# A change to a kernel

A Trainium2 kernel in raw Bass. Each change is traced through the code before it is run; then its result is given, and at the end why.

## The inputs

From the reference program:

~~~python
D_MODEL = 1024
BATCH = 1
SEQ = 512
DEPTH = 2
DEC_BATCH = 8
DEC_SEQ = 8
PAST_LEN = 1024
PAGE_SIZE = 128
N_A_LAYERS = DEPTH // 2
N_B_LAYERS = DEPTH - N_A_LAYERS
D_RNN = D_MODEL
N_LRU_BLOCKS = 8
LRU_BLOCK = D_RNN // N_LRU_BLOCKS
CONV_WIDTH = 4
LRU_C = 8.0
N_HEADS = 8
HEAD_DIM = D_MODEL // (2 * N_HEADS)
V_DIM = 2 * HEAD_DIM
D_FF = 2816
ROPE_THETA = 10000.0
Q_BLOCK = 128
NORM_EPS = 1e-6
N_ADA = 9
kernel_name = "yoco_hawk_diff_attn_macaron_adaln"
~~~

The reference program's inputs, by name, type and shape:

~~~text
x_prompt: float32 [1, 512, 1024]
x_sample: float32 [8, 8, 1024]
c_prompt: float32 [1, 1024]
c_sample: float32 [8, 1024]
state_conv: float32 [1, 8, 3, 1024]
state_h: float32 [1, 8, 1024]
cache_k: float32 [80, 128, 8, 2, 64]
cache_v: float32 [80, 128, 8, 128]
page_table: int32 [8, 8]
ada_w: float32 [2, 1024, 9216]
ada_b: float32 [2, 9216]
norm_g: float32 [2, 3, 1024]
ffn_w_gu: float32 [2, 2, 1024, 5632]
ffn_w_d: float32 [2, 2, 2816, 1024]
a_w_in: float32 [1, 1024, 2048]
a_conv_w: float32 [1, 4, 1024]
a_conv_b: float32 [1, 1024]
a_w_rg: float32 [1, 8, 128, 128]
a_b_rg: float32 [1, 1024]
a_w_ig: float32 [1, 8, 128, 128]
a_b_ig: float32 [1, 1024]
a_lambda: float32 [1, 1024]
a_w_out: float32 [1, 1024, 1024]
kv_ada_w: float32 [1024, 2048]
kv_ada_b: float32 [2048]
kv_norm_g: float32 [1024]
w_kv: float32 [1024, 2048]
b_w_q: float32 [1, 1024, 1024]
b_lambda: float32 [1, 4, 64]
b_subln_g: float32 [1, 128]
b_w_o: float32 [1, 1024, 1024]
final_g: float32 [1024]
~~~

## The kernel

This version passes the check below. Parts that the changes do not touch are left out, as marked.

~~~python
from contextlib import ExitStack
import math
import numpy as np
import concourse.bass as bass
from concourse import mybir
F32 = mybir.dt.float32
F32R = mybir.dt.float32r
I32 = mybir.dt.int32
ALU = mybir.AluOpType
ACT = mybir.ActivationFunctionType
AXX = mybir.AxisListType.X
P = 128
D_MODEL = 1024
SEQ = 512
DEC_BATCH = 8
DEC_SEQ = 8
PAST_LEN = 1024
PAGE = 128
N_HEADS = 8
HEAD_DIM = 64
# ... lines 21 to 27 left out
KT = D_MODEL // P
FT = D_FF // P
S_TOK = DEC_BATCH * DEC_SEQ
T = SEQ + S_TOK
TH = T // 2
PB = SEQ - TH
NC_ = 1 + DEC_BATCH
N_PAGES = PAST_LEN // PAGE
# ... lines 36 to 38 left out
TC = TPAD - PADS
TCH = TC // 2
S0 = SEQ + PADS
UNIT = 8 * 256
# ... lines 43 to 51 stand in the diff
N_MOD_TILES = 2 * ADA_TILES + 2 * KT
CONST = {}
_at = 0
for _name, _n in (("ident", P), ("ones", P), ("cond", KT * NC_), ("ada_b", N_MOD_TILES), ("norm_g", 6 * KT),
# ... lines 56 to 71 left out
CREDITS = {"k_out0": 16, "k_out1": 16, "v_out0": 16, "v_out1": 16, "w_done": 2, "w_lo": 2, "s0_free": 2,
           "s1_free": 2,
           "res_tmp": 1, "h_lo": 2,
           "rg_conv": NCV, "rg_scan": 2 * NSC, "rg_gate": NGA, "gates_done": 2, "rope_done": 2, "v_turned": 1,
           "v_ready": 2, "p_ready": 1, "att_ready": 2, "tp_done": 1, "attT_ready": 1, "pv_done": 8, "o_evac": 1,
           "nmx_ready": 1, "kg_done": 2, "ss_full": 1, "sp_ready": 1, "c_ready": 1, "at_done": 1,
           "at_ready": 1, "pvs_done": 1, "os_picked": 1, "os_evac": 1}
def trunk(nc, consts, xT, page_table, ada_w, w_gu, w_d8, w_d6, w_in, w_gate, w_out, w_kv, w_q, w_o, k_cache, v_cache,
          yT, conv_out, h_out, kT_out, v_prompt, v_sample):
    plan = []
    count = {"u": 0, "norm": 0, "stat": 1, "h": 0, "res": 0, "rope": 0}
    def stage(kind, units=0, **more):
        plan.append({"kind": kind, "units": units, **count, **more})
        count["u"] += units
    def norm(**more):
# ... lines 87 to 96 left out
        norm(sh=tile0 + 8 * chunk0, sc=tile0 + 8 * chunk0 + 8, g=CONST["norm_g"][0] + 8 * (3 * layer + 2 * which))
        first = 0
        for c, tiles in enumerate(CHUNKS):
            stage("up", tiles, src=w_gu[2 * layer + which], row=first)
# ... lines 101 to 106 left out
        norm(sh=tile0, sc=tile0 + 8, g=g)
# ... lines 108 to 114 left out
    stage("kv", 8, src=w_kv, row=0)
    count["rope"] += 8
    ffn(1, 0)
    mixer_norm(L1_TILE0 + 24, CONST["norm_g"][0] + 8 * 4)
    stage("q", 4, src=w_q, row=0)
    count["rope"] += 8
    stage("attention")
    count["h"] += 8
    down(src=w_o, k=8, sums=True, last=False, loaded=2, gate=(L1_TILE0 + 40, 1.0))
    ffn(1, 1)
    stage("final")
# ... lines 126 to 131 stand in the diff
        cst = sb("cst", [P, N_CONST])
        x = sb("x", [P, KT, T])
        raw = [sb(f"raw{j}", [P, UNIT]) for j in range(2)]
        w_hi = [sb("w_hi0", [P, 8, 256], F32R)]
        w_lo = [sb("w_lo0", [P, 8, 256], F32R)]
        mods = sb("mods", [P, N_MOD_TILES, NC_])
# ... lines 138 to 140 left out
        sg = [sb(f"sg{j}", [P, T]) for j in range(2)]
# ... lines 142 to 162 left out
        sums = [small[:, 168:170], small[:, 170:172]]
# ... lines 164 to 207 left out
        R = region
        hh_hi, hh_lo, h_hi, h_lo = R["hh_hi"], R["hh_lo"], R["h_hi"], R["h_lo"]
# ... lines 210 to 226 left out
        ps = ctx.enter_context(nc.psum_tensor("ps", [P, 8, 512], F32))
# ... lines 228 to 241 left out
        sems = {}
# ... lines 243 to 246 left out
        for name in ("cst_in", "x_in", "pt_in", "cond_ready", "setup_done", "setup_exp", "setup_step", "raw_full0",
                     "raw_full1", "w_hi", "out0_full", "ada_full", "pro_full", "ada_done", "ada_rows", "ada_evac",
                     "cst_late", "gate_ready", "c_zero", "os_rows", "rg_gelu", "ada_turned", "sq_full", "sq_sum",
                     "sq_last", "half_full", "res_half", "sums_full", "rstd_ready", "ln_ready", "mod_ready", "norm_t",
                     "norm_hi", "norm_lo", "norm_sv", "norm_sx", "norm_shi", "norm_s", "hh_free", "y_ready", "out_y",
                     "h_hi", "gw_full0", "gw_full1", "rope_swap", "rope_t2",
                     "kh_full0", "kh_full1", "vh_full0", "vh_full1", "sc_full", "masked",
# ... lines 254 to 259 stand in the diff
        def count(name, n):
            return n + CREDITS.get(name, 0)
        def credit(eng, *names):
# ... lines 263 to 266 left out
        def _(sp):
            credit(sp, "k_out0", "k_out1", "v_out0", "v_out1")
            sp.dma_start(cst[:, 0:LATE], consts[:, 0:LATE]).then_inc(sems["cst_in"], 16)
            sp.dma_start(x[:, :, :], xT).then_inc(sems["x_in"], 16)
# ... lines 271 to 276 stand in the diff
                for t in range(GROUP):
                    sp.dma_start(tile[:, t, :, :].rearrange("p k n -> p (k n)"), ada_w[GROUP * g + t])\
                        .then_inc(sems[full], 16)
            def unit_load(src, row, u, j):
                sp.wait_ge(sems["w_lo"], u - 1 + CREDITS["w_lo"])
                sp.dma_start(raw[j][:, 0:src.shape[-1]], src[row]).then_inc(sems[f"raw_full{j}"], 16)
                if u == 1:
                    sp.dma_start(cst[:, LATE:N_CONST], consts[:, LATE:N_CONST]).then_inc(sems["cst_late"], 16)
                    sp.dma_start(pt_sb[:, :], page_table).then_inc(sems["pt_in"], 16)
                if u in GROUP_LOADS:
# ... lines 287 to 298 left out
            def v_load(b, p):
                page = page_of(b, p, v_cache)
                if b:
                    sp.wait_ge(sems["v_used"], N_PAGES * (b - 1) + p + 1)
                sp.dma_start(vr[p][:, :], v_cache[bass.ds(page, 1)].rearrange("o p n -> p (o n)"))\
                    .then_inc(sems[f"v_full{p}"], 16)
            def head_load(h):
                j = h % 2
                if h >= 2:
                    sp.wait_ge(sems["pv_done"], 4 * (h - 1) + CREDITS["pv_done"])
                sp.dma_start(kh[j][:, :], kT_out[h, :, 0:SEQ]).then_inc(sems[f"kh_full{j}"], 16)
                sp.dma_start(vh[j][:, :, :], v_prompt[h]).then_inc(sems[f"vh_full{j}"], 16)
            for s in plan:
                u0 = s["u"]
                if s["units"]:
                    for i in range(s.get("loaded", 0) // 2, s["units"] // 2):
                        for j in range(2):
# ... lines 316 to 322 stand in the diff
                                for r in range(2):
                                    sp.wait_ge(sems[f"k_out{r}"], 16 * 4 + CREDITS[f"k_out{r}"])
                                    sp.wait_ge(sems[f"v_out{r}"], 16 * 8 + CREDITS[f"v_out{r}"])
                                sp.dma_start(ks[:, :, :], kT_out[:, :, SEQ:T].rearrange("h p s -> p h s"))\
                                    .then_inc(sems["s_small"], 16)
                                sp.dma_start(vs[:, :, :], v_sample.rearrange("h s e -> s h e"))\
                                    .then_inc(sems["s_small"], 16)
                            if s["kind"] == "rglru":
                                sp.wait_ge(sems["gates_done"], 2 * i + j - 1 + CREDITS["gates_done"])
                                sp.dma_start(gw[j], w_gate[2 * i + j]).then_inc(sems[f"gw_full{j}"], 16)
                if s["kind"] == "attention":
# ... lines 334 to 343 stand in the diff
                                k_load(n + 2, g)
                        if n == 2:
                            for j in range(2):
                                unit_load(w_o, j, u0 + j, j)
                        if n + 1 < DEC_BATCH:
                            for p in range(N_PAGES):
                                v_load(n + 1, p)
                        if n + 2 < N_HEADS:
                            head_load(n + 2)
                if s["kind"] == "kv":
                    sp.wait_ge(sems["rg_conv"], NCV * KT + CREDITS["rg_conv"])
                    sp.wait_ge(sems["rg_scan"], NSC * KT + CREDITS["rg_scan"])
# ... lines 356 to 366 left out
        def _(pe):
            credit(pe, "os_picked", "w_done", "gates_done", "v_turned", "tp_done", "pv_done", "kg_done",
                   "ss_full", "at_done", "pvs_done")
            def ada_burst(g):
                tile, full, use = (ada_pro, "pro_full", 1) if g == 1 else (ada, "ada_full", max(g, 1))
                pe.wait_ge(sems[full], 16 * GROUP * use)
                if g >= 2:
                    pe.wait_ge(sems["ada_evac"], g - 1)
                for k in range(KT):
                    for t in range(GROUP):
                        mm = pe.matmul(ps[32 * t:32 * t + 32, 4 + g % 2, 0:256], act_c[:, k, :], tile[:, t, k, :],
                                       start=(k == 0), stop=(k == KT - 1))
                mm.then_inc(sems["ada_done"], 1)
            def ada_turn(g):
                pe.wait_ge(sems["ada_rows"], g + 1)
                for t in range(2):
                    at = 256 + GROUP * NC_ * t
                    mm = pe.matmul(ps[:, 4 + g % 2, at:at + GROUP * NC_], ada_row[g % 2][:, P * t:P * t + P],
                                   c("fold"), start=True, stop=True)
                mm.then_inc(sems["ada_turned"], 1)
            def tile_products(j, half_tile, rhs_hi, rhs_lo, s, k_tiles, ready, first, done):
                for k in range(k_tiles):
                    if ready:
                        pe.wait_ge(sems[ready], first + k + 1 + CREDITS[ready])
                    whi = w_hi[j][:, k, P * half_tile:P * half_tile + P]
                    wlo = w_lo[j][:, k, P * half_tile:P * half_tile + P]
                    for n in range(2):
                        for r in (rhs_hi, rhs_lo):
                            pe.matmul(ps[:, 2 * s + n, 0:TH], whi, r[:, k, TH * n:TH * n + TH],
                                      start=(k == 0 and r is rhs_hi), stop=False)
                    for n in range(2):
# ... lines 398 to 414 stand in the diff
                    for k in range(KT):
                        pe.wait_ge(sems["norm_lo"], 16 * norm + 8 * n + k + 1)
                        end = n == 1 and k == KT - 1
                        for t in range(2):
# ... lines 419 to 432 stand in the diff
                tile_products(j, 0, h_hi, h_lo, 0, kt, None, 0, "out0_full")
                pe.wait_ge(sems["s1_free"], u + CREDITS["s1_free"])
# ... lines 435 to 445 stand in the diff
                pe.wait_ge(sems["s1_free"], u + CREDITS["s1_free"])
                for k in range(KT):
                    pe.wait_ge(sems["h_lo"], first + k + 1 + CREDITS["h_lo"])
                    for t in range(2):
                        for n in range(2):
                            mm = part(j, t, n, k, h_hi, h_lo, KT)
                        if k == KT - 1:
                            mm.then_inc(sems["w_done" if t else "out0_full"], 1)
            def products_by_half(j, first):
                for n in range(2):
                    if n == 1:
                        pe.wait_ge(sems["ss_lo"], 1)
                    for k in range(KT):
                        if n == 0:
                            pe.wait_ge(sems["h_lo"], first + k + 1 + CREDITS["h_lo"])
                        whi, wlo = w_hi[j][:, k, 0:P], w_lo[j][:, k, 0:P]
                        for w, r in ((whi, h_hi), (whi, h_lo), (wlo, h_hi)):
                            mm = pe.matmul(ps[:, n, 0:TH], w, r[:, k, TH * n:TH * n + TH],
                                           start=(k == 0 and w is whi and r is h_hi), stop=(k == KT - 1 and w is wlo))
                mm.then_inc(sems["out0_full"], 1)
            def unit(u, j, rhs_hi, rhs_lo, k_tiles, ready, first, between=None, by_half=False):
                pe.wait_ge(sems["w_lo"], u + 1 + CREDITS["w_lo"])
                pe.wait_ge(sems["s0_free"], u + CREDITS["s0_free"])
# ... lines 469 to 471 left out
                    tile_products(j, 0, rhs_hi, rhs_lo, 0, k_tiles, ready if j == 0 else None, first, "out0_full")
# ... lines 473 to 476 left out
                pe.wait_ge(sems["s1_free"], u + CREDITS["s1_free"])
                tile_products(j, 1, rhs_hi, rhs_lo, 1, k_tiles, None, 0, "w_done")
# ... lines 479 to 484 left out
            def last_sums(st, n):
                pe.wait_ge(sems["sq_last"], 2 * st + n + 1)
                pe.matmul(ps[:, 6 + n, 0:TH], ones, sg[1][:, TH * n:TH * n + TH], start=False, stop=True)\
                    .then_inc(sems["sums_full"], 1)
            def turn_v(u, m):
                pe.wait_ge(sems["s1_free"], u + 1 + CREDITS["s1_free"])
# ... lines 491 to 502 left out
            for s in plan:
                u0, norm = s["u"], s["norm"] - 1
                sums = s["stat"] - 1
                if s["kind"] == "rglru":
                    def gates(n, j, i):
                        if n == 0:
                            pe.wait_ge(sems["ada_evac"], BURSTS[u0] + 1)
# ... lines 510 to 512 left out
                        for g in range(2):
                            for q in range(2):
                                mm = pe.matmul(ps[:, 4 + 2 * g + q, 0:TCH], gw[j][:, P * g:P * g + P],
                                               xc[j][:, TCH * q:TCH * q + TCH], start=True, stop=True)
                        mm.then_inc(sems["gates_done"], 1)
                    first_unit(u0, 0, norm, sums)
                    for i in range(0, KT // 2 - 1):
                        for j in range(2):
                            unit(u0 + 2 * i + j + 1, 1 - j, hh_hi, hh_lo, KT, None, 0,
                                 between=lambda: gates(2 * i + j, j, i))
                    unit(u0 + KT - 1, 1, hh_hi, hh_lo, KT, None, 0, between=lambda: gates(KT - 2, 0, KT // 2 - 1))
                    gates(KT - 1, 1, KT // 2 - 1)
                if s["kind"] in ("up", "kv", "q"):
# ... lines 526 to 534 stand in the diff
                            pe.wait_ge(sems["s1_free"], u + CREDITS["s1_free"])
                            turn_v(u - 1, m - 1)
                            for k in range(KT):
                                for t in range(2):
                                    for n in range(2):
                                        mm = part(j, t, n, k, hh_hi, hh_lo, KT)
                                    if k == KT - 1 and t == 0:
                                        mm.then_inc(sems["out0_full"], 1)
                                mm.then_inc(sems["w_done" if k == KT - 1 else "hh_free"], 1)
                        else:
                            unit(u, j, hh_hi, hh_lo, KT, None, 0,
                                 between=(lambda: turn_v(u - 1, m - 1)) if s["kind"] == "kv" else None)
                if s["kind"] == "down":
                    h_all = s["h"]
                    for m in range(s["units"]):
                        kt = s["k"]
# ... lines 551 to 558 left out
                if s["kind"] == "attention":
                    def scores(i, j, t):
                        n = P * (i + 1)
                        pe.wait_ge(sems["p_ready"], t + CREDITS["p_ready"])
                        for m in range(2):
                            rows = slice(64 * m, 64 * m + 64)
                            mm = pe.matmul(ps[:, 4 + m, 0:n], oT[rows, t // 4, P * i:P * i + P], kh[j][rows, 0:n],
                                           start=True, stop=True)
                        mm.then_inc(sems["sc_full"], 1)
                    def turn(n, i, t, more):
# ... lines 569 to 572 left out
                        for b in range(i + 1):
                            mm = pe.transpose(ps[:, 6, P * b:P * b + P], att[:, P * b:P * b + P], ident)
# ... lines 575 to 611 left out
                    def page_outputs(b, g):
                        if g == 0:
                            pe.wait_ge(sems["at_ready"], b + 1 + CREDITS["at_ready"])
                        for p in range(4 * g, 4 * g + 4):
                            pe.wait_ge(sems[f"v_full{p}"], 16 * b + 16)
                            for q in range(4):
                                mm = pe.matmul(ps[32 * q:32 * q + 16, 2, 0:256],
# ... lines 619 to 621 left out
                        if g == 1:
                            for q in range(4):
                                at = PAST_LEN // 2 + 16 * q
                                mm = pe.matmul(ps[32 * q:32 * q + 16, 2, 0:256], aT[0:S_TOK, at:at + 16],
# ... lines 626 to 628 left out
                    def pick(b):
                        pe.wait_ge(sems["os_rows"], b + 1)
                        picks = ident.rearrange("p (q c) -> p q c", c=32)
                        for t in range(2):
                            mm = pe.matmul(ps[:, 3, 0:S_TOK].rearrange("p (q h s) -> p q h s", q=4, h=2)[:, :, t, :],
# ... lines 634 to 645 left out
                    def round_(n, j, more):
                        for i in range(4):
# ... lines 648 to 659 left out
                            if t + 1 < 4 * N_HEADS:
                                scores_ahead(t + 1)
                            turn(n, i, t, more)
# ... lines 663 to 669 stand in the diff
                        page_scores(0, g)
                    new_scores(0, 0)
                    scores_ahead(0)
# ... lines 673 to 679 left out
        def _(act):
            credit(act, "rg_gate", "p_ready", "attT_ready", "sp_ready", "at_ready")
            def split_unit(u, j):
                act.wait_ge(sems[f"raw_full{j}"], 16 * (u[0] + 1))
# ... lines 684 to 689 stand in the diff
            act.wait_ge(sems["c_zero"], 1)
            act.activation(act_c[:, :, 0:NC_], c("cond").rearrange("p (k n) -> p k n", n=NC_), ACT.Silu)\
               .then_inc(sems["cond_ready"], 1)
# ... lines 693 to 696 left out
            def ada_rows(g):
                act.wait_ge(sems["ada_done"], g + 1)
                act.activation(ada_row[g % 2], ps[:, 4 + g % 2, 0:256], ACT.Copy).then_inc(sems["ada_rows"], 1)
            def square(st, k):
                act.wait_ge(sems["sq_sum"], 8 * st + k)
                act.activation(sg[k % 2][:, :], x[:, k, :], ACT.Square).then_inc(sems["sq_full"], 1)
            def square_half(st, n):
                act.wait_ge(sems["sq_sum"], 8 * st + KT - 1)
                cols = slice(TH * n, TH * n + TH)
                act.activation(sg[1][:, cols], x[:, KT - 1, cols], ACT.Square).then_inc(sems["sq_last"], 1)
            def statistics(st, n):
                act.wait_ge(sems["sums_full"], 2 * st + n + 1)
                cols = rstd[:, TH * n:TH * n + TH]
# ... lines 710 to 713 left out
            def norm_hi(s, n, k):
                i = 8 * n + k
                cols = slice(TH * n, SEQ if n else TH)
                act.wait_ge(sems["norm_t"], 16 * s["norm"] + i + 1)
                act.activation(hh_hi[:, k, cols], ring[i % 4][:, 0:cols.stop - cols.start], ACT.Identity,
                               bias=mods[:, s["sh"] + k, 0:1]).then_inc(sems["norm_hi"], 1)
            def norm_first(s, sums, freed):
                act.wait_ge(sems["ada_evac"], s["sh"] // 8 + 1)
                for k in range(KT):
                    if freed and k < KT - 1:
                        act.wait_ge(sems["hh_free"], k + 1)
                    elif freed:
                        act.wait_ge(sems["w_done"], s["u"] + CREDITS["w_done"])
# ... lines 727 to 739 stand in the diff
            for k in range(KT - 1):
                square(0, k)
            for n in range(2):
# ... lines 743 to 746 left out
            for g in range(2):
                ada_rows(g)
            split_unit((0, 0), 0)
            for at, s in enumerate(plan):
                u0, h0 = s["u"], s["h"]
                if s["kind"] == "norm":
# ... lines 753 to 759 stand in the diff
                if s["kind"] == "up":
                    if s["rope"] == 8 and s["row"] == 0:
# ... lines 762 to 768 stand in the diff
                            act.wait_ge(sems["out0_full"], u + 1)
                            act.wait_ge(sems["s1_free"], u - 1 + CREDITS["s1_free"])
                            act.activation(halves(sg[j][:, :]), slot(0), ACT.Silu).then_inc(sems["s0_free"], 1)
                            if u in BURSTS and u not in firsts:
                                ada_rows(BURSTS[u])
                            act.wait_ge(sems["s1_free"], u + 1 + CREDITS["s1_free"])
                            act.activation(h_hi[:, 2 * i + j, :], hf[j][:, :], ACT.Copy).then_inc(sems["h_hi"], 1)
                if s["kind"] == "down":
                    if "loaded" in s:
                        act.wait_ge(sems["v_used"], N_PAGES * DEC_BATCH)
                    def squares(u, k):
                        act.wait_ge(sems["s0_free"], u + 1 + CREDITS["s0_free"])
                        square(s["stat"], k)
                        if k < KT - 2:
                            act.wait_ge(sems["s1_free"], u + 1 + CREDITS["s1_free"])
# ... lines 784 to 798 left out
                        act.wait_ge(sems["s1_free"], u0 + s["units"] + CREDITS["s1_free"])
# ... lines 800 to 805 left out
                        act.wait_ge(sems["out0_full"], u + 1)
# ... lines 807 to 810 left out
                           .then_inc(sems["s0_free"], 1)
                    def square_y(n):
                        u = u0 + n
                        act.wait_ge(sems["w_done"], u + 1 + CREDITS["w_done"])
                        act.wait_ge(sems["s1_free"], u + CREDITS["s1_free"])
# ... lines 816 to 841 left out
                        act.activation(h_hi[:, n, :], hf[j][:, :], ACT.Copy).then_inc(sems["h_hi"], 1)
# ... lines 843 to 888 left out
                                act.wait_ge(sems["w_done"], u + 1 + CREDITS["w_done"])
                                act.wait_ge(sems["v_turned"], 2 * i + j + CREDITS["v_turned"])
                                act.activation(halves(vraw[:, :]), slot(1), ACT.Copy).then_inc(sems["s1_free"], 1)
# ... lines 892 to 940 left out
                        act.activation(h_hi[:, h, 0:SEQ], oT[:, h, 0:SEQ], ACT.Copy).then_inc(sems["h_hi"], 1)
# ... lines 942 to 972 left out
        def _(dve):
# ... lines 974 to 1046 left out
            def split_unit(u, j):
                dve.wait_ge(sems["w_hi"], u + 1)
                dve.wait_ge(sems["w_done"], u - 1 + CREDITS["w_done"])
                dve.tensor_tensor(w_lo[j][:, :, :].rearrange("p k n -> p (k n)"), raw[j][:, :],
                                  w_hi[j][:, :, :].rearrange("p k n -> p (k n)").bitcast(F32),
                                  ALU.subtract).then_inc(sems["w_lo"], 1)
            def ada_bias(g):
                dve.wait_ge(sems["ada_turned"], g + 1)
                turned = ps[:, 4 + g % 2, 256:256 + 8 * NC_].rearrange("p (t q n) -> p q t n", t=2, q=GROUP)
                bias = c("ada_b")[:, 8 * g:8 * g + 8].rearrange("p (q t) -> p q t", t=2)
                dve.tensor_tensor(mods[:, 8 * g:8 * g + 8, :].rearrange("p (q t) n -> p q t n", t=2), turned,
                                  bias.unsqueeze(3).to_broadcast([P, GROUP, 2, NC_]),
                                  ALU.add).then_inc(sems["ada_evac"], 1)
# ... lines 1060 to 1066 left out
                dve.wait_ge(sems["ada_evac"], s["sc"] // 8 + 1)
# ... lines 1068 to 1072 left out
            def norm_gain(s, n, k):
                i = 8 * n + k
                cols = slice(TH * n, SEQ if n else TH)
                dve.scalar_tensor_tensor(ring[i % 4][:, 0:cols.stop - cols.start], x[:, k, cols], mod_a[:, k, 0:1],
                                         rstd[:, cols], ALU.mult, ALU.mult).then_inc(sems["norm_t"], 1)
            def norm_low(s, n, k):
                i = 8 * n + k
                cols = slice(TH * n, SEQ if n else TH)
                dve.wait_ge(sems["norm_hi"], 16 * s["norm"] + i + 1)
                dve.scalar_tensor_tensor(hh_lo[:, k, cols], ring[i % 4][:, 0:cols.stop - cols.start],
                                         mods[:, s["sh"] + k, 0:1], hh_hi[:, k, cols].bitcast(F32), ALU.add,
                                         ALU.subtract).then_inc(sems["norm_lo"], 1)
            def after_kv(s):
                return s["norm"] and plan[plan.index(s) - 1]["kind"] == "kv"
            def norm_first(s):
# ... lines 1088 to 1098 stand in the diff
                by_kb = s_mod.rearrange("p (k b c) -> p k b c", k=KT, b=DEC_BATCH)
                dve.wait_ge(sems["rstd_ready"], 2 * s["stat"])
                dve.tensor_tensor(by_k, x[:, :, SEQ:T], rstd[:, SEQ:T].unsqueeze(1).to_broadcast([P, KT, S_TOK]),
                                  ALU.mult).then_inc(sems["norm_sv"], 1)
                dve.wait_ge(sems["norm_sv"], 2 * norm + 1)
                dve.tensor_tensor(by_kb, by_kb, mod_a[:, :, 1:NC_].unsqueeze(3).to_broadcast(
                    [P, KT, DEC_BATCH, DEC_SEQ]), ALU.mult).then_inc(sems["norm_sv"], 1)
                dve.wait_ge(sems["norm_sv"], 2 * norm + 2)
                dve.tensor_tensor(by_kb, by_kb, mods[:, sh:sh + 8, 1:NC_].unsqueeze(3).to_broadcast(
                    [P, KT, DEC_BATCH, DEC_SEQ]), ALU.add).then_inc(sems["norm_sx"], 1)
                norm_gain(s, 1, 0)
                norm_gain(s, 1, 1)
                dve.wait_ge(sems["norm_sx"], norm + 1)
                dve.wait_ge(sems["norm_shi"], norm + 1)
                dve.tensor_tensor(hh_lo[:, :, SEQ:T], by_k, hh_hi[:, :, SEQ:T].bitcast(F32), ALU.subtract)\
                   .then_inc(sems["norm_s"], 1)
                norm_low(s, 1, 0)
# ... lines 1116 to 1121 stand in the diff
                add_square(0, k)
            for g in range(2):
                ada_bias(g)
            modulation(plan[0])
            split_unit(0, 0)
            def residual(u, k, t, res, half=None):
                if half:
                    dve.wait_ge(sems["half_full"], half)
                    dve.scalar_tensor_tensor(x[:, k, 0:TH], ps[:, 2 * t, 0:TH], mod_g[:, k, 0:1], x[:, k, 0:TH],
                                             ALU.mult, ALU.add).then_inc(sems["res_half"], 1)
                    dve.wait_ge(sems["w_done"], u + 1 + CREDITS["w_done"])
                else:
                    dve.wait_ge(sems["w_done" if t else "out0_full"], count("w_done" if t else "out0_full", u + 1))
# ... lines 1135 to 1138 left out
                dve.wait_ge(sems["s0_free" if t else "s1_free"], count("s0_free" if t else "s1_free", u + t))
# ... lines 1140 to 1144 left out
                   .then_inc(sems["s1_free" if t else "s0_free"], 1)
            def rope(u, t, r, scale, out, swap, a, b):
                dve.wait_ge(sems["w_done" if t else "out0_full"], count("w_done" if t else "out0_full", u + 1))
                dve.wait_ge(sems["rope_swap"], r + 1)
                dve.scalar_tensor_tensor(halves(a[:, :]), slot(t), scale, halves(c("cos")), ALU.mult, ALU.mult)\
                   .then_inc(sems["s1_free" if t else "s0_free"], 1)
# ... lines 1151 to 1160 left out
            gates_set = 0
            for at, s in enumerate(plan):
                u0, h0 = s["u"], s["h"]
# ... lines 1164 to 1170 stand in the diff
                        dve.wait_ge(sems["rstd_ready"], 2 * s["stat"] - 1 + n)
                        for k in range(KT):
# ... lines 1173 to 1179 stand in the diff
                            dve.wait_ge(sems["w_done"], u + 1 + CREDITS["w_done"])
                            dve.wait_ge(sems["s0_free"], u + 1 + CREDITS["s0_free"])
                            dve.wait_ge(sems["h_lo"], h - 1 + CREDITS["h_lo"])
                            dve.tensor_tensor(halves(hf[j][:, :]), halves(sg[j][:, :]), slot(1), ALU.mult)\
                               .then_inc(sems["s1_free"], 1)
                            if u in BURSTS:
                                ada_bias(BURSTS[u])
                if s["kind"] == "down":
                    if "loaded" in s:
                        dve.wait_ge(sems["v_used"], N_PAGES * DEC_BATCH)
                    if s["gate"]:
                        tile, half = s["gate"]
                        dve.wait_ge(sems["ada_evac"], tile // 8 + 1)
# ... lines 1193 to 1220 left out
                        dve.wait_ge(sems["s0_free"], u + 1 + CREDITS["s0_free"])
# ... lines 1222 to 1249 left out
                                                 ALU.mult).then_inc(sems["s1_free"], 1)
                        dve.wait_ge(sems["s1_free"], u + 1 + CREDITS["s1_free"])
# ... lines 1252 to 1278 left out
                        dve.wait_ge(sems["h_lo"], h0 + n - 1 + CREDITS["h_lo"])
# ... lines 1280 to 1329 left out
                if s["kind"] == "attention":
# ... lines 1331 to 1422 left out
                       .then_inc(sems["ss_n"], 1)
                    dve.wait_ge(sems["ss_hi"], 1)
                    dve.tensor_tensor(h_lo[:, :, SEQ:T], samples, h_hi[:, :, SEQ:T].bitcast(F32), ALU.subtract)\
                       .then_inc(sems["ss_lo"], 1)
# ... lines 1427 to 1444 stand in the diff
                    pool.wait_ge(sems["rope_done"], 2 * N_HEADS + CREDITS["rope_done"])
                    for b in range(0, DEC_BATCH):
                        pool.wait_ge(sems["ss_full"], b + CREDITS["ss_full"])
                        for m in range(2):
# ... lines 1449 to 1455 left out
                        pool.wait_ge(sems["h_hi"], h0 + h + 1)
                        pool.tensor_tensor(h_lo[:, h, 0:SEQ], oT[:, h, 0:SEQ], h_hi[:, h, 0:SEQ].bitcast(F32),
                                           ALU.subtract).then_inc(sems["h_lo"], 1)
def constants():
    out = {"ident": np.eye(P), "ones": np.ones((P, P)),
           "causal": np.where(np.arange(P)[None] <= np.arange(P)[:, None], 0, NEG)}
    half = HEAD_DIM // 2
# ... lines 1463 to 1467 left out
    row = np.arange(P)
# ... lines 1469 to 1476 left out
def kernel(**inputs):
# ... lines 1478 to 1483 left out
    def units(w):
        k, n = w.shape
        return np.ascontiguousarray(w.reshape(k // P, P, n // 256, 256).transpose(2, 1, 0, 3)).reshape(n // 256, P, -1)
    def paired(wa, wb):
        k, n = wa.shape
        both = np.stack([w.reshape(k // P, P, n // P, P) for w in (wa, wb)], axis=3)
# ... lines 1490 to 1547 left out
~~~

## The check

Each version is built for the chip and then run in the instruction-level simulator with its race detector on. The run must end, and the outputs must be finite and agree with the reference within bounds. A version can fail by a data race, a semaphore race, a deadlock, NaN or inf, wrong values, a read of memory that it has not written, or a refusal by the build. The simulator fills memory that was never written with NaN and refuses most reads of bytes that still belong to an earlier tile.

## Change 1, to the kernel above

~~~diff
--- before.py
+++ after.py
@@ -43,9 +43,10 @@
 CHUNKS = (8, 8, 6)
 STRIP_ORDER = (0, 2, 4, 6, 1, 3, 5, 7)
 GROUP = 4
-BURST_UNITS = (3, 8, 13, 18, 23, 34, 46, 55, 61, 67, 73, 80, 88, 95, 100, 104, 109, 122)
+BURST_UNITS = (3, 8, 13, 18, 23, 34, 46, 55, 61, 67, 73, 80, 88, 95, 100, 104, 122, 130)
 BURSTS = {u: g + 2 for g, u in enumerate(BURST_UNITS)}
-GROUP_LOADS = {(1 if g == 2 else 46 if g == 8 else BURST_UNITS[g - 3] + 4): g for g in range(2, 20)}
+GROUP_LOADS = {(1 if g == 2 else 46 if g == 8 else 128 if g == 19 else BURST_UNITS[g - 3] + 4): g
+               for g in range(2, 20)}
 ADA_TILES = N_ADA * KT
 KV_TILE0 = ADA_TILES
 L1_TILE0 = ADA_TILES + 2 * KT
@@ -126,6 +127,8 @@
     assert N_MOD_TILES == 8 * (2 + len(BURSTS))
     u_out = next(s["u"] + s["units"] for s in plan if s["kind"] == "rglru")
     firsts = {s["u"] for s in plan if s["kind"] == "norm"}
+    pairs = {u: i for i, u in enumerate(s["u"] for s in plan if s["kind"] == "up" and s["row"] == 0)}
+    h_out_o = next(s["h"] for s in plan if "loaded" in s)
     with ExitStack() as ctx:
         def sb(name, shape, dt=F32, where=None):
             return (where or ctx).enter_context(nc.sbuf_tensor(name, shape, dt))
@@ -254,6 +257,7 @@
                      "coef_ready", "att_part", "s_small", "k_full0", "k_full1", *[f"v_full{i}" for i in range(N_PAGES)],
                      "qbd_zero", "qbd_ready", "smasked", "smax", "snmx", "srs", "so_sq", "so_ln", "so_sum",
                      "so_rs", "so_n", "ss_sq", "ss_sum", "ss_ln", "ss_rs", "ss_n", "ss_hi", "ss_lo", "v_used",
+                     "pair_full", "pair_gate", "pair_prod", "pair_hi",
                      "state_out",
                      "rg_pad", *CREDITS):
             sem(name)
@@ -271,6 +275,9 @@
             def group_load(g):
                 if g == 8:
                     sp.wait_ge(sems["rg_scan"], NSC * KT + CREDITS["rg_scan"])
+                if g == 19:
+                    sp.wait_ge(sems["ss_lo"], 1)
+                    sp.wait_ge(sems["h_lo"], h_out_o + CREDITS["h_lo"])
                 if g >= 2:
                     sp.wait_ge(sems["ada_done"], 1 if g == 2 else g)
                 tile, full = (ada_pro, "pro_full") if g == 1 else (ada, "ada_full")
@@ -316,7 +323,7 @@
                             unit_load(s["src"], s["row"] + 2 * i + j, u0 + 2 * i + j, j)
                             if s["kind"] == "q" and (i, j) == (1, 0):
                                 sp.wait_ge(sems["pt_in"], 16)
-                                sp.wait_ge(sems["ada_done"], N_MOD_TILES // 8)
+                                sp.wait_ge(sems["ada_done"], N_MOD_TILES // 8 - 1)
                                 sp.wait_ge(sems["w_done"], u0 + CREDITS["w_done"])
                                 for g in range(2):
                                     k_load(0, g)
@@ -334,10 +341,12 @@
                     sp.wait_ge(sems["w_done"], u0 + CREDITS["w_done"])
                     for h in range(2):
                         head_load(h)
-                    for p in range(N_PAGES):
+                    for p in range(4):
                         v_load(0, p)
                     for g in range(2):
                         k_load(1, g)
+                    for p in range(4, N_PAGES):
+                        v_load(0, p)
                     for n in range(DEC_BATCH):
                         if n + 2 < DEC_BATCH:
                             for g in range(2):
@@ -398,17 +407,19 @@
                         mm = pe.matmul(ps[:, 2 * s + n, 0:TH], wlo, rhs_hi[:, k, TH * n:TH * n + TH],
                                        start=False, stop=(k == k_tiles - 1))
                 mm.then_inc(sems[done], 1)
-            def part(j, t, n, k, rhs_hi, rhs_lo, k_tiles):
+            def part(j, t, n, k, rhs_hi, rhs_lo, k_tiles, bank=None):
                 cols = slice(TH * n, TH * n + TH)
                 whi, wlo = w_hi[j][:, k, P * t:P * t + P], w_lo[j][:, k, P * t:P * t + P]
-                out = ps[:, 2 * t + n, 0:TH]
+                out = ps[:, 2 * t + (n if bank is None else bank), 0:TH]
                 pe.matmul(out, whi, rhs_hi[:, k, cols], start=(k == 0), stop=False)
                 pe.matmul(out, whi, rhs_lo[:, k, cols], start=False, stop=False)
                 return pe.matmul(out, wlo, rhs_hi[:, k, cols], start=False, stop=(k == k_tiles - 1))
-            def first_unit(u, j, norm, sums, between=None):
+            def first_unit(u, j, norm, sums):
                 pe.wait_ge(sems["w_lo"], u + 1 + CREDITS["w_lo"])
                 pe.wait_ge(sems["s0_free"], u + CREDITS["s0_free"])
                 pe.wait_ge(sems["s1_free"], u + CREDITS["s1_free"])
+                ada_burst(BURSTS[u])
+                last_sums(sums, 1)
                 for n in range(2):
                     if n == 1:
                         pe.wait_ge(sems["norm_s"], norm + 1)
@@ -419,14 +430,36 @@
                             mm = part(j, t, n, k, hh_hi, hh_lo, KT)
                             if end:
                                 mm.then_inc(sems["w_done" if t else "out0_full"], 1)
-                        if (n, k) == (0, 1) and sums:
-                            last_sums(sums, 1)
-                        if (n, k) == (0, 3) and between:
-                            between()
+                ada_turn(BURSTS[u])
+            def first_pair(u, norm, sums, between=None):
+                pe.wait_ge(sems["w_lo"], u + 1 + CREDITS["w_lo"])
+                pe.wait_ge(sems["s0_free"], u + CREDITS["s0_free"])
+                pe.wait_ge(sems["s1_free"], u + CREDITS["s1_free"])
+                if u in BURSTS:
+                    ada_burst(BURSTS[u])
+                if sums:
+                    last_sums(sums, 1)
+                for n in range(2):
+                    for m in range(2):
+                        if n == 0 and m == 1:
+                            pe.wait_ge(sems["w_lo"], u + 2 + CREDITS["w_lo"])
+                        if n == 1:
+                            pe.wait_ge(sems["pair_prod"], 2 * pairs[u] + m + 1)
+                        if n == 1 and m == 0:
+                            pe.wait_ge(sems["norm_s"], norm + 1)
+                        for k in range(KT):
+                            if m == 0:
+                                pe.wait_ge(sems["norm_lo"], 16 * norm + 8 * n + k + 1)
+                            for t in range(2):
+                                mm = part(m, t, n, k, hh_hi, hh_lo, KT, bank=m)
+                                if k == KT - 1 and n == 1:
+                                    mm.then_inc(sems["w_done" if t else "out0_full"], 1)
+                            if (n, m, k) == (0, 0, 3) and between:
+                                between()
+                        if n == 0:
+                            mm.then_inc(sems["pair_full"], 1)
                     if n == 0 and u in BURSTS:
-                        ada_burst(BURSTS[u])
-                if u in BURSTS:
-                    ada_turn(BURSTS[u])
+                        ada_turn(BURSTS[u])
             def unit_with_sums(u, j, kt, st):
                 pe.wait_ge(sems["w_lo"], u + 1 + CREDITS["w_lo"])
                 pe.wait_ge(sems["s0_free"], u + CREDITS["s0_free"])
@@ -435,11 +468,10 @@
                 for n in range(2):
                     for k in range(kt):
                         mm = part(j, 1, n, k, h_hi, h_lo, kt)
-                        if n == 1 and k == 1:
+                        if n == 1 and k == kt - 2:
                             acc_sums(st)
-                        if n == 1 and k == kt - 3:
-                            last_sums(st, 0)
                     mm.then_inc(sems["w_done" if n else "half_full"], 1)
+                last_sums(st, 0)
             def unit_by_k(u, j, first):
                 pe.wait_ge(sems["w_lo"], u + 1 + CREDITS["w_lo"])
                 pe.wait_ge(sems["s0_free"], u + CREDITS["s0_free"])
@@ -526,9 +558,13 @@
                     after_kv = s["kind"] == "up" and s["rope"] == N_HEADS and s["row"] == 0
                     for m in range(s["units"]):
                         u, j = u0 + m, m % 2
-                        if u in firsts:
-                            first_unit(u, j, norm, 0 if after_kv else sums,
+                        if u in pairs:
+                            first_pair(u, norm, 0 if after_kv else sums,
                                        between=(lambda: turn_v(u0 - 1, KT - 1)) if after_kv else None)
+                        elif u - 1 in pairs:
+                            continue
+                        elif u in firsts:
+                            first_unit(u, j, norm, sums)
                         elif s["kind"] == "kv" and m == KT - 1:
                             pe.wait_ge(sems["w_lo"], u + 1 + CREDITS["w_lo"])
                             pe.wait_ge(sems["s0_free"], u + CREDITS["s0_free"])
@@ -663,7 +699,7 @@
                             weigh(n, i, j, t)
                         pick(n)
                     pe.wait_ge(sems["w_done"], u0 + CREDITS["w_done"])
-                    pe.wait_ge(sems["ada_evac"], N_MOD_TILES // 8)
+                    pe.wait_ge(sems["ada_evac"], N_MOD_TILES // 8 - 1)
                     pe.wait_ge(sems["rope_done"], 2 * N_HEADS + CREDITS["rope_done"])
                     pe.wait_ge(sems["s_small"], 32)
                     for g in range(2):
@@ -684,6 +720,15 @@
                 act.wait_ge(sems["w_done"], u[1] - 1 + CREDITS["w_done"])
                 act.activation(w_hi[j][:, :, :].rearrange("p k n -> p (k n)"), raw[j][:, :], ACT.Copy)\
                    .then_inc(sems["w_hi"], 1)
+            def split_half(u, j, half):
+                if half == 0:
+                    act.wait_ge(sems[f"raw_full{j}"], 16 * (u // 2 + 1))
+                    act.wait_ge(sems["w_done"], u - 1 + CREDITS["w_done"])
+                part = slice(4 * half, 4 * half + 4)
+                cols = slice(4 * 256 * half, 4 * 256 * half + 4 * 256)
+                done = act.activation(w_hi[j][:, part, :].rearrange("p k n -> p (k n)"), raw[j][:, cols], ACT.Copy)
+                if half == 1:
+                    done.then_inc(sems["w_hi"], 1)
             def look_ahead(u0, i, j):
                 split_unit((u0 // 2 + i + j, u0 + 2 * i + j + 1), 1 - j)
             act.wait_ge(sems["cst_in"], 16)
@@ -727,13 +772,29 @@
                     norm_hi(s, 0, k)
                     if k == 3 and sums:
                         statistics(sums, 1)
+                    if s["u"] in pairs and not freed and k in (4, 6):
+                        split_half(s["u"] + 1, 1, (k - 4) // 2)
+            def pair_gate(u, m, n):
+                if n == 0:
+                    act.wait_ge(sems["pair_full"], 2 * pairs[u] + m + 1)
+                else:
+                    act.wait_ge(sems["out0_full"], u + m + 1)
+                act.activation(sg[1 - n][:, TH * m:TH * m + TH], ps[:, m, 0:TH], ACT.Silu)\
+                   .then_inc(sems["s0_free" if n else "pair_gate"], 1)
+            def pair_hi(u, m, n):
+                if n == 0:
+                    act.wait_ge(sems["pair_prod"], 2 * pairs[u] + m + 1)
+                else:
+                    act.wait_ge(sems["s1_free"], u + m + 1 + CREDITS["s1_free"])
+                act.activation(h_hi[:, m, TH * n:TH * n + TH], sg[1 - n][:, TH * m:TH * m + TH], ACT.Copy)\
+                   .then_inc(sems["h_hi" if n else "pair_hi"], 1)
             def norm_second(s):
                 act.wait_ge(sems["norm_sx"], s["norm"] + 1)
                 act.activation(hh_hi[:, :, SEQ:T], s_mod.rearrange("p (k c) -> p k c", k=KT), ACT.Copy)\
                    .then_inc(sems["norm_shi"], 1)
                 for k in range(KT):
                     norm_hi(s, 1, k)
-                    if k == 3 and s["u"] in BURSTS:
+                    if k == 3 and s["u"] in BURSTS and s["u"] not in pairs:
                         ada_rows(BURSTS[s["u"]])
             act.wait_ge(sems["x_in"], 16)
             act.wait_ge(sems["sq_sum"], 1)
@@ -753,7 +814,17 @@
                     after_kv = at and plan[at - 1]["kind"] == "kv"
                     if not after_kv:
                         norm_first(s, s["stat"] - 1, False)
+                    elif u0 in pairs:
+                        split_unit((u0 // 2, u0 + 1), 1)
+                    if u0 in pairs:
+                        if u0 in BURSTS:
+                            ada_rows(BURSTS[u0])
+                        pair_gate(u0, 0, 0)
                     norm_second(s)
+                    if u0 in pairs:
+                        pair_gate(u0, 1, 0)
+                        for m in range(2):
+                            pair_hi(u0, m, 0)
                     if after_kv:
                         act.wait_ge(sems["v_ready"], KT + CREDITS["v_ready"])
                         store_v(KT - 1)
@@ -762,7 +833,14 @@
                         for j in range(2):
                             act.wait_ge(sems[f"k_out{j}"], 16 * 4 + CREDITS[f"k_out{j}"])
                             act.wait_ge(sems[f"v_out{j}"], 32 * 4 + CREDITS[f"v_out{j}"])
-                    for i in range(0, s["units"] // 2):
+                    if u0 in pairs:
+                        pair_gate(u0, 0, 1)
+                        look_ahead(u0, 0, 1)
+                        pair_hi(u0, 0, 1)
+                        pair_gate(u0, 1, 1)
+                        pair_hi(u0, 1, 1)
+                        act.wait_ge(sems["h_lo"], h0 + 2 + CREDITS["h_lo"])
+                    for i in range(1 if u0 in pairs else 0, s["units"] // 2):
                         for j in range(2):
                             u, h = u0 + 2 * i + j, h0 + 2 * i + j
                             look_ahead(u0, i, j)
@@ -1088,11 +1166,24 @@
                 dve.wait_ge(sems["h_lo"], s["h"] + CREDITS["h_lo"])
                 dve.wait_ge(sems["s1_free"], s["u"] - (1 if after_kv(s) else 0) + CREDITS["s1_free"])
                 dve.wait_ge(sems["rstd_ready"], 2 * s["stat"] - 1)
-                norm_gain(s, 0, 0)
-                for k in range(1, KT):
+                for k in range(2):
                     norm_gain(s, 0, k)
-                    norm_low(s, 0, k - 1)
-                norm_low(s, 0, KT - 1)
+                for k in range(2, KT):
+                    if k >= 4:
+                        dve.wait_ge(sems["norm_lo"], 16 * s["norm"] + k - 3)
+                    norm_gain(s, 0, k)
+                    norm_low(s, 0, k - 2)
+                for k in range(KT - 2, KT):
+                    norm_low(s, 0, k)
+            def pair_prod(u, m, n):
+                if n == 0:
+                    dve.wait_ge(sems["pair_gate"], 2 * pairs[u] + m + 1)
+                else:
+                    dve.wait_ge(sems["w_done"], u + m + 1 + CREDITS["w_done"])
+                    dve.wait_ge(sems["s0_free"], u + m + 1 + CREDITS["s0_free"])
+                both = sg[1 - n][:, TH * m:TH * m + TH]
+                dve.tensor_tensor(both, both, ps[:, 2 + m, 0:TH], ALU.mult)\
+                   .then_inc(sems["s1_free" if n else "pair_prod"], 1)
             def norm_second(s):
                 norm, sh = s["norm"], s["sh"]
                 by_k = s_mod.rearrange("p (k c) -> p k c", k=KT)
@@ -1116,6 +1207,8 @@
                 for k in range(2, KT):
                     norm_gain(s, 1, k)
                     norm_low(s, 1, k - 1)
+                    if k == 3 and s["u"] in pairs:
+                        pair_prod(s["u"], 0, 0)
                 norm_low(s, 1, KT - 1)
             clear_sums()
             for k in range(KT - 1):
@@ -1164,7 +1257,13 @@
                 if s["kind"] == "norm":
                     if not after_kv(s):
                         norm_first(s)
+                    if u0 in pairs:
+                        split_unit(u0 + 1, 1)
                     norm_second(s)
+                    if u0 in pairs:
+                        if u0 in BURSTS:
+                            ada_bias(BURSTS[u0])
+                        pair_prod(u0, 1, 0)
                 if s["kind"] == "final":
                     for n in range(2):
                         cols = slice(TH * n, TH * n + TH)
@@ -1173,7 +1272,11 @@
                             dve.scalar_tensor_tensor(y[:, k, cols], x[:, k, cols], c("final_g")[:, k:k + 1],
                                                      rstd[:, cols], ALU.mult, ALU.mult).then_inc(sems["y_ready"], 1)
                 if s["kind"] == "up":
-                    for i in range(0, s["units"] // 2):
+                    if u0 in pairs:
+                        pair_prod(u0, 0, 1)
+                        split_unit(u0 + 2, 0)
+                        pair_prod(u0, 1, 1)
+                    for i in range(1 if u0 in pairs else 0, s["units"] // 2):
                         for j in range(2):
                             u, h = u0 + 2 * i + j, h0 + 2 * i + j
                             split_unit(u + 1, 1 - j)
@@ -1427,18 +1530,32 @@
         @block.gpsimd
         def _(pool):
             credit(pool, "h_lo")
+            def pair_lo(u, h, m, n):
+                if n == 0:
+                    pool.wait_ge(sems["pair_hi"], 2 * pairs[u] + m + 1)
+                else:
+                    pool.wait_ge(sems["h_hi"], count("h_hi", h + m + 1))
+                cols = slice(TH * n, TH * n + TH)
+                low = pool.tensor_tensor(h_lo[:, m, cols], sg[1 - n][:, TH * m:TH * m + TH],
+                                         h_hi[:, m, cols].bitcast(F32), ALU.subtract)
+                if n == 1:
+                    low.then_inc(sems["h_lo"], 1)
             def lo_part(tile, k, hi, lo, hi_sem, n, lo_sem):
                 pool.wait_ge(sems[hi_sem], count(hi_sem, n + 1))
                 pool.tensor_tensor(lo[:, k, :], tile[:, :], hi[:, k, :].bitcast(F32), ALU.subtract)\
                     .then_inc(sems[lo_sem], 1)
             for s in plan:
                 h0 = s["h"]
+                if s["u"] in pairs and s["kind"] == "up":
+                    for n in range(2):
+                        for m in range(2):
+                            pair_lo(s["u"], h0, m, n)
                 if s["kind"] in ("up", "rglru"):
-                    for i in range(0, s["units"] // 2):
+                    for i in range(1 if s["u"] in pairs else 0, s["units"] // 2):
                         for j in range(2):
                             lo_part(hf[j], 2 * i + j, h_hi, h_lo, "h_hi", h0 + 2 * i + j, "h_lo")
                 if s["kind"] == "q":
-                    pool.wait_ge(sems["ada_done"], N_MOD_TILES // 8)
+                    pool.wait_ge(sems["ada_done"], N_MOD_TILES // 8 - 1)
                     pool.memset(qbd[:, :], 0.0).then_inc(sems["qbd_zero"], 1)
                 if s["kind"] == "attention":
                     pool.wait_ge(sems["qbd_zero"], 1)
~~~

### Trace

1. Hunks in order.
- Constants: bursts g=18 and g=19 move to units 122 and 130; group 19 is loaded at unit 128.
- `pairs`, `h_out_o`, and four semaphores `pair_*` are added.
- SP: `group_load(19)` gets two waits; `ada_done` 20 becomes 19; v and k page loads of sequence 0/1 are reordered.
- PE: `part` gets `bank`; `first_unit` moves its burst and `last_sums` to the front; `first_pair` (banks 0-3) is new; `unit_with_sums` delays its sums; dispatch skips unit `u0+1`.
- ACT: `split_half`, `pair_gate`, `pair_hi` on `sg`, `h_hi`.
- DVE: `norm_first` reordered over `ring`, `pair_prod`, splits moved.
- Pool: `pair_lo`; qbd wait 19.

2. Numbering. A chunk is 8+4, 8+4 and 6+4 units, so an ffn is 34 units. The mixer starts at 34, ffn(0,1) at 46, kv at 80, ffn(1,0) at 88, q at 122, the w_o down at 126, ffn(1,1) at 130. Thus `pairs = {0:0, 46:1, 88:2, 130:3}` and `firsts` holds 0, 34, 46, 80, 88, 122, 130. Every pair unit is even, so `w_hi[m]` matches `j`. `first_unit` remains for 34, 80, 122, all in `BURSTS` (g=7, 13, 18), so its unconditional lookup is defined.

3. Do modulation groups still arrive in time? For ffn(1,1), `tile0` = 88, shift tile 136 is g=17, scale 144 is g=18, gate 152 is g=19. Groups 17 and 18 are at units 104 and 122, before the norm at 130; g=19 is added to `mods` in the norm stage at 130, before the first down. The w_o gate tile 128 is g=16, at unit 100. All in order.

4. Group 19's load waits `ada_done` 19, which burst 18 at unit 122 supplies, and before that `ss_lo` and `h_lo` at `h_out_o + 2`. `ss_lo` and `h_lo` come from the end of attention, and none needs unit 129. Attention waits for `ada_evac` 19, which groups 0 to 18 give. No cycle. Whether `act_c` or `ada_row` lies under an attention buffer is on lines left out.

5. Early bursts: at 46, g=8 writes bank 4 after `s0_free` and `s1_free` say that every earlier unit was emptied; the gate outputs in banks 4-7 were consumed before the first down unit's last products. At 88, g=14 also uses bank 4; the bank of `turn_v` is left out. `ada_evac` ≥ g-1 is met by older groups in each case.

6. Sums. `unit_with_sums` now runs `acc_sums` at k = kt-2 (6 or 4) and `last_sums(st, 0)` after `w_done`. `square_half(st, 0)` depends on the half residual through `half_full`, incremented earlier, so nothing waits in a ring. `last_sums(…, 1)` now precedes the first pair product; it needs `sq_last`, from the squares of x before the norm. ACT's `statistics(sums, 1)` at k=3 finds it issued.

7. `first_pair`, first half. m=0 writes banks 0 and 2, m=1 banks 1 and 3. `pair_full` sits on the last matmul; the Trainium skill states that MATMULs start and complete in program order, so bank m and 2+m are whole. ACT reads bank m, DVE reads 2+m after `pair_gate`. PE re-enters banks 0/2 only after `pair_prod` 2p+1 and banks 1/3 after 2p+2. While ACT reads bank 0 and DVE bank 2, PE is in 1/3. The bank × quadrant collision rule is kept.

8. Second half. m=0 increments `out0_full` (bank 0) and then `w_done` (bank 2); m=1 does the same with banks 1 and 3. `s0_free` and `s1_free` rise once per unit, as unit u0+2's waits need. Each group starts at k=0 for its bank, and only one group is open per bank.

9. Deadlock at u=46? PE: burst, sums, m=0 after `norm_lo` 8 of the half; m=1 needs unit 47 split. ACT splits it at k=4 and 6 inside `norm_first`, DVE right after its `norm_first`. DVE `pair_prod(46,0,0)` at k=3 of `norm_second` needs `pair_gate`, which ACT issues before its own `norm_second`. `ada_rows(8)` precedes that; `ada_turn` follows PE's first half; DVE `ada_bias` waits on it, then runs `pair_prod(46,1,0)`, whose gate ACT issues after `norm_second`. Every wait points backwards. At 88 `split_unit` replaces `split_half`; `raw_full1` index u//2+1 equals 45 both ways.

10. Unit 48: ACT `look_ahead(46,0,1)` waits `w_done` 47+2, m=0 finished; DVE splits it between its two second-half products. The loop resumes at i=1 with unit 49's split. Nothing is split twice.

11. `ring` in DVE `norm_first`: order gain0, gain1, gain2, low0, gain3, low1, then gain4 into `ring[0]`. Could gain4 pass low0's read? `norm_lo` ≥ 16·norm+1 waits for low0, and low0 waited for ACT's read. At k=7 the wait is for low3 and low4 is already issued. In `norm_second`, the `norm_sv` waits on DVE's own later instructions cover low4 to low7.

12. `sg`: n=0 uses `sg[1]`, last read by `last_sums(…,1)`, now ahead of `pair_full` on PE. n=1 uses `sg[0]`. DVE multiplies in place, one PSUM operand and one SBUF, legal. Pool reads `sg` and `h_hi`, both SBUF. Before unit u0+2's Silu reuses `sg[0]`, ACT waits `h_lo` ≥ h0+2+2, pair m=1 of n=1. `pair_lo` with n=0 carries no increment, but the n=1 one follows it on every core, and each core works in order. PE reads `h_lo` after that count.

13. After kv (u=88): the guard on `k_out{j}` and `v_out{j}` stands at the head of "up". `pair_gate(88,0,0)`, `pair_gate(88,1,0)` and `pair_hi(88,m,0)` now run before it, and before `store_v(KT - 1)`. If the k or v staging lies in `sg[1]` or the first slots of `h_hi`/`h_lo`, this races. The staging allocations are among the lines left out, so no conflict can be shown. The choice of `sg[1]` for n=0 fits a plan that avoids other aliases, but proves nothing.

14. Attention loads: v pages 0-3, k of sequence 1, then v pages 4-7; each has its own full semaphore, so PE sees the same counts.

15. Weighing: bank rotation, semaphore counts and engine order close on printed lines. The riskiest new accesses are the writes of `sg[1]` and `h_hi` at unit 88 ahead of the output guard; elsewhere `pair_full` behind `last_sums` closes `sg[1]`. That one place stays open, with a data race as the likely form if it fails. The forecast is a narrow pass.

Verdict before the run: it passes the check (chance of passing: 57 in 100).

### Result

The version failed with a data race.

~~~text
RaceCondition: Single-core race (core 0)
WRITE(h_hi) without proper synchronization with prior op READ(rk1) that updates s_k_out1 to 80, but this WRITE only waited on s_k_out1 >= 64. The prior op is SDMA packets on HWDGE queue of Activation (qActDynamicHW) engines 0,1,2,3,4,5,6,7,8,9,10,11,12,13,14,15 (#19 on engine 0).
Prior Instruction I-21801 : ACT DMACopy wait:S[s_rope_done]>=10 out=[dt.float32@out_kT_out_set+516096:[[576, 128], [1, 576]]] in=[dt.float32@rk1_set:[[576, 128], [1, 576]]] queue=qActDynamicHW mode=Copy oob_is_err=True cce_op=AluOpType.bypass single_packet=False ant_dge_precooked=True  update:S[s_k_out1]+=16
Current Instruction I-21835 : ACT Activation wait:S[s_pair_prod]>=6 out=[dt.float32r@h_hi_set+576:[[4608, 128], [1, 288]]] in=[dt.float32@sg1_set+288:[[576, 128], [1, 288]], 0, 1, 0] func=ActivationFunctionType.Copy  update:S[s_pair_hi]++1
~~~

## Trying a fix

Step 13 found it. At unit 88 `pair_hi(u0, 1, 0)` writes `h_hi` at +576, where `rk1` lies, having waited only for `s_k_out1` 64; the last store brings 80, the guard's value. Both `pair_hi` calls must follow that guard and `store_v(KT - 1)`.

~~~diff
--- before.py
+++ after.py
@@ -824,6 +824,4 @@
                     if u0 in pairs:
                         pair_gate(u0, 1, 0)
-                        for m in range(2):
-                            pair_hi(u0, m, 0)
                     if after_kv:
                         act.wait_ge(sems["v_ready"], KT + CREDITS["v_ready"])
@@ -835,4 +833,6 @@
                             act.wait_ge(sems[f"v_out{j}"], 32 * 4 + CREDITS[f"v_out{j}"])
                     if u0 in pairs:
+                        for m in range(2):
+                            pair_hi(u0, m, 0)
                         pair_gate(u0, 0, 1)
                         look_ahead(u0, 0, 1)
~~~

The guard now precedes both `h_hi` writes, and Pool's `h_lo` writes follow through `pair_hi`. PE and DVE never wait for `pair_hi` before the last v tile is turned, so no cycle arises; the other pairs keep their order. The early `sg[1]` writes came before the reported one without a message. What remains is the time after unit 88: `qbd`, `act_c` and group 19 rest on left-out aliases. Chance of passing: 72 in 100.

The patched version passed the check.

The pass confirms that the reported write of `h_hi` had to stand behind the guard; the patched version was not run on a chip. It cures the fault, and Pool's first-half `h_lo` writes follow. It gives up the early start of both `pair_hi` calls at unit 88; the other pairs keep their ACT order. The pass does not single out `store_v(KT - 1)`, since both moved behind it together.

## Why change 1 failed

Short of its full count a DMA's own semaphore does not prove it complete, as the Trainium skill's page on DMA states, so a compute write to a buffer that one of ACT's stores reads needs a wait that covers the last store. In the passing kernel the first write of `h_hi` here stood in the "up" loop, behind the guard.

A chip could be harmed too: a late store could put SiLU products into `kT_out` (not run).

The trace in hindsight. Step 13 found the place, then dropped it with "no conflict can be shown", and step 15 forecast a pass. It did not ask which writes the guard stood ahead of in the passing kernel. In the passing kernel it is followed on ACT by writes of `w_hi`, `sg` and `h_hi`, with `h_lo` and `hf` written behind them by Pool and DVE. Change 1 moves the first `w_hi`, `sg`, `h_hi` and `h_lo` writes of that stage ahead of a wait that covers the last k and v stores, so a race was much the likelier reading.

Of the buffers that step 13 names, the message shows the fault on `h_hi`. The patched version still issues both n=0 `pair_gate` calls, which write `sg[1]`, before the guard, and it passes.

Step 12 needs one more link at unit 88. There `first_pair` gets `sums` 0, because of `0 if after_kv else sums`, so the `last_sums` call ahead of `pair_full` is the one that `first_unit` makes at unit 80, earlier in PE's program order.

To carry over. When a change pulls a buffer's first write into an earlier stage, list the waits that the old place stood behind. A full-count wait on outgoing DMAs there suggests that the buffer may reuse their source bytes.
